# A change to a kernel

A Trainium2 kernel in raw Bass. Each change is traced through the code before it is run; then its result is given, and at the end why.

## The inputs

From the reference program:

~~~python
D_MODEL = 2048
BATCH = 1
SEQ = 512
DEPTH = 2
D_MIX = D_MODEL
N_GROUPS = 4
GROUP_W = D_MIX // N_GROUPS
ROPE_THETA = 500000.0
NORM_EPS = 1e-6
Q_BLOCK = 128
RW_HEAD = 64
RW_HEADS = GROUP_W // RW_HEAD
RW_DECAY_LORA = 32
RW_A_LORA = 32
RW_V_LORA = 32
RW_GN_EPS = 64e-5
RW_COLS = 3 * GROUP_W + RW_DECAY_LORA + RW_A_LORA
ML_HEADS = 4
ML_HEAD = GROUP_W // ML_HEADS
ML_CONV = 4
ML_CHUNK = 64
ML_COLS = 4 * GROUP_W + 2 * ML_HEADS
MLA_HEADS = 4
MLA_V = GROUP_W // MLA_HEADS
MLA_NOPE = 128
MLA_ROPE = 64
MLA_QK = MLA_NOPE + MLA_ROPE
MLA_Q_LORA = 384
MLA_KV_LORA = 256
MLA_COLS = MLA_Q_LORA + MLA_KV_LORA + MLA_ROPE
DA_HEADS = 4
DA_V = GROUP_W // DA_HEADS
DA_QK = DA_V // 2
DA_ROT = DA_QK // 4
DA_COLS = 3 * GROUP_W
IN_WIDTHS = (D_MIX, RW_COLS, ML_COLS, MLA_COLS, DA_COLS)
N_IN = sum(IN_WIDTHS)
kernel_name = 'hybrid_rwkv7_mlstm_mla_diffattn_parallel_heads'
~~~

The reference program's inputs, by name, type and shape:

~~~text
x: float32 [1, 512, 2048]
norm_g: float32 [2, 2048]
w_in: float32 [2, 2048, 7944]
w_out: float32 [2, 2048, 2048]
branch_beta: float32 [2, 4]
rw_mu: float32 [2, 1600]
rw_w0: float32 [2, 512]
rw_w_up: float32 [2, 32, 512]
rw_a0: float32 [2, 512]
rw_a_up: float32 [2, 32, 512]
rw_v0: float32 [1, 512]
rw_v_dn: float32 [1, 512, 32]
rw_v_up: float32 [1, 32, 512]
rw_k_k: float32 [2, 512]
rw_k_a: float32 [2, 512]
rw_r_k: float32 [2, 8, 64]
rw_ln_w: float32 [2, 512]
rw_ln_b: float32 [2, 512]
ml_conv_w: float32 [2, 4, 1024]
ml_conv_b: float32 [2, 1024]
ml_i_b: float32 [2, 4]
ml_f_b: float32 [2, 4]
ml_norm_g: float32 [2, 512]
mla_q_norm_g: float32 [2, 384]
mla_kv_norm_g: float32 [2, 256]
mla_w_q_b: float32 [2, 384, 768]
mla_w_kv_b: float32 [2, 256, 1024]
mla_q_g: float32 [2, 192]
mla_k_g: float32 [2, 192]
da_q_g: float32 [2, 64]
da_k_g: float32 [2, 64]
da_lq1: float32 [2, 64]
da_lk1: float32 [2, 64]
da_lq2: float32 [2, 64]
da_lk2: float32 [2, 64]
da_sub_g: float32 [2, 128]
~~~

## The kernel

This version passes the check below. Parts that the changes do not touch are left out, as marked.

~~~python
from contextlib import ExitStack
import math
import numpy as np
import concourse.bass as bass
from concourse import mybir
F32 = mybir.dt.float32
F32R = mybir.dt.float32r
ALU = mybir.AluOpType
ACT = mybir.ActivationFunctionType
AX = mybir.AxisListType.X
P = 128
D, T, DEPTH = 2048, 512, 2
NT = T // P
KT = D // P
G = 512
EPS = 1e-6
GN_EPS = 64e-5
HEADS = 4
# ... lines 19 to 22 left out
Z0 = 0
RW0 = D
RW_COLS = 3 * G + 64
ML0 = RW0 + RW_COLS
MLA0 = ML0 + 4 * G + 8
DA0 = MLA0 + 704
N_IN = DA0 + 3 * G
# ... lines 30 to 49 stand in the diff
                  ("ml_norm_g", 4), ("mla_q_norm_g", 3), ("mla_kv_norm_g", 2), ("mla_q_g", 2),
# ... lines 51 to 54 left out
CONST = {}
# ... lines 56 to 69 left out
def constants():
# ... lines 71 to 113 left out
    for h in range(HEADS):
# ... lines 115 to 119 left out
    put("sel_u4", s4)
# ... lines 121 to 135 stand in the diff
            return ctx.enter_context(nc.sbuf_tensor(name, shape, dt))
        def sem(name):
            return ctx.enter_context(nc.semaphore(name))
        h_hi = sb("h_hi", [P, KT, T], F32R)
        h_lo = sb("h_lo", [P, KT, T], F32R)
        raw = sb("raw", [P, N_RAW, G])
        w_hi = sb("w_hi", [P, N_SPLIT, G], F32R)
        w_lo = sb("w_lo", [P, N_SPLIT, G], F32R)
# ... lines 144 to 148 left out
        stage = sb("stage", [P, 4, T])
        ARENA = 24832
        arena = sb("arena", [P, ARENA])
        def carve(at, *shape):
            n = int(np.prod(shape))
            assert at + n <= ARENA, (at, n)
            v = arena[:, at:at + n]
            if len(shape) == 2:
                v = v.rearrange("p (a b) -> p a b", a=shape[0])
            if len(shape) == 3:
                v = v.rearrange("p (a b c) -> p a b c", a=shape[0], b=shape[1])
            return v
        class Region:
            def __init__(self, at=0):
                self.at = at
# ... lines 164 to 167 left out
        def const(name, region=None, first=0):
            at, n = CONST[name]
            return (always if region is None else region)[:, at - first:at - first + n]
        ps_proj = ctx.enter_context(nc.psum_tensor("ps_proj", [P, 4, 512], F32))
        ps = ctx.enter_context(nc.psum_tensor("ps", [P, 4, 512], F32))
        p_dram = nc.dram_tensor("projected", (4 * NG, P, T), F32, kind="Internal").ap()
        y_dram = nc.dram_tensor("gated", (KT, P, T), F32, kind="Internal").ap()
# ... lines 175 to 182 stand in the diff
        half_w0, half_a0, half_v0 = small[:, 4:8], small[:, 8:12], small[:, 12:16]
# ... lines 184 to 192 left out
        lam_prod = small[:, 29:31]
# ... lines 194 to 209 stand in the diff
                nc.vector.memset(small[:, 0:60], 0.0).then_inc(s_flags, 1)
                nc.vector.memset(half_flag, 0.0).then_inc(s_flags, 1)
                nc.vector.memset(lam_init, 0.8 - 0.6).then_inc(s_flags, 1)
                nc.vector.memset(one_m_lam_init, 1.0 - (0.8 - 0.6)).then_inc(s_flags, 1)
                nc.vector.memset(rows[:], 0.0).then_inc(s_flags, 1)
                dve.wait_ge(s_flags, 6)
        rg = Region()
# ... lines 217 to 250 left out
        rg = Region()
# ... lines 252 to 256 left out
        la_p = carve(la_p_at, NT, T)
# ... lines 258 to 261 left out
        la_v = rg(NT, G)
# ... lines 263 to 265 left out
        la_pt = rg(NT, T)
# ... lines 267 to 271 left out
        cos_da, sin_da = const("cos_da", at_const, ATT_CONST[0]), const("sin_da", at_const, ATT_CONST[0])
# ... lines 273 to 285 stand in the diff
        ml_acc = rg(2, T)
        ml_sil = rg(2, T)
        ml_v = rg(NT, G)
# ... lines 289 to 309 left out
        s_x_scaled = sem("x_scaled")
# ... lines 311 to 319 stand in the diff
        s_proj_copied = sem("proj_copied")
        s_out_done = sem("out_done")
        s_out_added = sem("out_added")
        s_out_kept = sem("out_kept")
        s_x_prefetched = sem("x_prefetched")
        s_z_loaded = sem("z_loaded")
        s_z_tanh = sem("z_tanh")
        s_y_ready = sem("y_ready")
        s_y_kept = sem("y_kept")
# ... lines 329 to 416 left out
        s_da_sums = sem("da_sums")
        s_da_rs_ready = sem("da_rs_ready")
        s_da_qk_ready = sem("da_qk_ready")
        s_da_half = sem("da_half")
        s_da_osq_ready = sem("da_osq_ready")
        s_da_osum_mm = sem("da_osum_mm")
        s_da_ors_ready = sem("da_ors_ready")
# ... lines 424 to 426 left out
        s_raw_loaded = [sem(f"raw_loaded_{s}") for s in range(N_RAW)]
        s_act_order = sem("act_order")
        s_dve_order = sem("dve_order")
        s_last = sem("layer_last")
        of_layer = range(s_first.num, s_last.num + 1)
        def steps_of_weights():
# ... lines 433 to 441 stand in the diff
            raw_count[n % N_RAW] += 16 * len(pieces)
            raw_target.append(raw_count[n % N_RAW])
        with nc.Fori(0, DEPTH) as layer:
            with nc.Block() as block:
                @block.sync
                def _(sp):
# ... lines 448 to 489 left out
                    for n, (source, k, pieces) in enumerate(weight_steps):
                        if n >= N_RAW:
                            sp.wait_ge(s_raw_split, n - N_RAW + 1)
                        at = 0
                        for c0, width in pieces:
                            sp.dma_start(raw[:, n % N_RAW, at:at + width],
                                         a[source][layer, k * P:(k + 1) * P, c0:c0 + width]
                                         ).then_inc(s_raw_loaded[n % N_RAW], 16)
                            at += width
                @block.gpsimd
                def _(pool):
                    for n in range(len(weight_steps)):
                        pool.wait_ge(s_raw_loaded[n % N_RAW], raw_target[n])
                        if n >= N_SPLIT:
# ... lines 504 to 511 stand in the diff
                    mm, turn = nc.tensor.matmul, nc.tensor.transpose
                    progress = Progress()
                    def project(steps):
                        for n in steps:
                            g, k = divmod(n, KT)
                            pe.wait_ge(s_raw_split, n + 1)
                            if g == 0:
                                pe.wait_ge(s_h_split, k + 1)
                            for m in range(4):
                                if k == 0 and g:
                                    pe.wait_ge(s_proj_copied, 4 * (g - 1) + m + 1)
                                w1, w2 = w_hi[:, n % N_SPLIT, :], w_lo[:, n % N_SPLIT, :]
                                part = slice(m * P, (m + 1) * P)
                                h1, h2 = h_hi[:, k, :], h_lo[:, k, :]
                                if g in TOKEN_MAJOR:
                                    products = ((h1[:, part], w1), (h1[:, part], w2), (h2[:, part], w1))
                                else:
                                    products = ((w1[:, part], h1), (w1[:, part], h2), (w2[:, part], h1))
                                for j, (lhsT, rhs) in enumerate(products):
                                    last = mm(ps_proj[:, m, :], lhsT, rhs, start=(k == 0 and j == 0),
                                              stop=(k == KT - 1 and j == 2))
                                if k == KT - 1 and m < 3:
                                    last.then_inc(s_proj_done, 1)
# ... lines 535 to 540 stand in the diff
                    mm(ps[:, 1, 0:2], ones[0:64, :], lam_prod[0:64, :], start=True, stop=True
# ... lines 542 to 544 left out
                    for k in range(KT):
# ... lines 546 to 551 left out
                    pe.wait_ge(s_h_split, KT)
# ... lines 553 to 559 left out
                    for hp in range(4):
                        if hp:
                            pe.wait_ge(s_y_ready, hp)
# ... lines 563 to 638 left out
                        for h in range(2):
                            half = slice(64 * h, 64 * h + 64)
                            for i in range(NT):
                                j = 4 * h + i
                                pt = slice(i * P, (i + 1) * P)
# ... lines 644 to 681 left out
                        fill()
# ... lines 683 to 692 stand in the diff
                        mm(ps[:, 0, :], ones, la_sq[:, j, :], start=(j == 0), stop=(j == 2))
# ... lines 694 to 699 left out
                    for i in range(NT):
                        for j in range(2):
                            last = mm(ps[:, i, :], la_in[:, 3 + j, i * P:(i + 1) * P],
                                      la_wkv[:, j, :].rearrange("p (h c) -> p h c", h=HEADS)[:, :, P:2 * P],
                                      start=(j == 0), stop=(j == 1))
# ... lines 705 to 711 stand in the diff
                        last.then_inc(s_probs_turned, 1)
                        fill()
                        pe.wait_ge(s_probs_t_copied, NT * (n + 1))
                        for j in range(NT):
                            last = mm(ps[:, 0, j * P:T], v[:, j, h * P:(h + 1) * P], pt[:, j, j * P:T],
                                      start=(j == 0), stop=(j == NT - 1))
                        last.then_inc(s_pv_done, 1)
                    for h in range(HEADS):
                        if h:
                            pe.wait_ge(s_y_ready, 4 + h)
# ... lines 722 to 741 left out
                        for i in range(NT):
                            qs, ks = slice(i * P, (i + 1) * P), slice(0, (i + 1) * P)
                            mm(ps[:, i, ks], la_q[:, qs], la_k[:, ks], start=True, stop=False)
                            mm(ps[:, i, ks], la_qp[0:64, qs], la_kp[0:64, ks], start=False, stop=False)
# ... lines 746 to 754 stand in the diff
                        last = mm(ps[:, 3, 4 * i:4 * i + 4], ml_gt[0:36, i * P:(i + 1) * P], sel_u4[0:36, :],
# ... lines 756 to 758 left out
                    for h in range(HEADS):
                        if h:
                            pe.wait_ge(s_y_ready, 8 + h)
# ... lines 762 to 781 left out
# ... lines 782 to 789 stand in the diff
                        pe.wait_ge(s_da_squared, h + 1)
                        mm(ps[:, 0, :], bones, da_sq[:, 0, :], start=True, stop=True)
# ... lines 792 to 800 stand in the diff
                                for m in range(2):
                                    half, b = slice(64 * m, 64 * m + 64), 2 * (i % 2) + m
# ... lines 803 to 833 stand in the diff
# ... lines 834 to 837 left out
                    def evacuate(steps):
                        for g in groups_ended(steps):
                            for m in range(4):
                                if m < 3:
                                    act.wait_ge(s_proj_done, 3 * g + m + 1)
                                else:
                                    act.wait_ge(s_split_used, KT * (g + 1))
                                if g:
                                    act.wait_ge(s_stored[m], 16 * g)
# ... lines 847 to 859 stand in the diff
                        act.dma_start(y_dram[tile], yo).then_inc(s_y_kept, 16)
# ... lines 861 to 868 stand in the diff
                    nc.scalar.activation(lam2, ps[:, 1, 0:2], ACT.Exp).then_inc(s_da_lam_exp, 1)
                    act.wait_ge(s_par_ready, 1)
                    for k in range(KT):
                        act.wait_ge(s_x_turned, k + 1)
                        nc.scalar.activation(h_hi[:, k, :], ps[:, k % 4, :], ACT.Copy, scale=col("norm_g", k)).then_inc(s_h_hi_ready, 1)
                    act.dma_start(rw_const, a["const"][:, RW_CONST[0]:RW_CONST[1]]).then_inc(s_rw_first_loaded, 16)
                    act.dma_start(rw_wup[0:32, :], a["rw_w_up"][layer]).then_inc(s_rw_first_loaded, 16)
# ... lines 876 to 882 stand in the diff
                    act.dma_start(rw_v[:, 2:4, 1:T + 1], p_dram[4 * G_V + 2:4 * G_V + 4].rearrange("j p t -> p j t")).then_inc(s_rw_first_loaded, 16)
                    act.dma_start(rw_in[:, 0, 1:T + 1], p_dram[4 * G_R]).then_inc(s_rw_rk_loaded, 16)
                    act.dma_start(rw_in[:, 1, 1:T + 1], p_dram[4 * G_K]).then_inc(s_rw_rk_loaded, 16)
                    act.wait_ge(s_rw_shifted, 1)
                    nc.scalar.activation(rw_lora[0:32, 1:T + 1], rw_lora[0:32, 1:T + 1], ACT.Tanh).then_inc(s_rw_lora_tanh, 1)
                    for hp in range(4):
                        act.wait_ge(s_rw_lora_mm, hp + 1)
                        link(nc.scalar.activation(rw_t[:, 0, :], ps[:, 0, :], ACT.Tanh, scale=0.5, bias=half_w0[:, hp:hp + 1]))
                        link(nc.scalar.activation(rw_t[:, 1, :], ps[:, 1, :], ACT.Tanh, scale=0.5, bias=half_a0[:, hp:hp + 1]))
                        nc.scalar.activation(rw_t[:, 2, :], ps[:, 2, :], ACT.Tanh, scale=0.5, bias=half_v0[:, hp:hp + 1]).then_inc(s_rw_sig_tanh, 1)
# ... lines 893 to 896 left out
                        nc.scalar.activation(rw_wi, rw_c, ACT.Exp, scale=-1.0).then_inc(s_rw_decay_exp, 1)
# ... lines 898 to 901 left out
                        if hp < 3:
                            act.dma_start(rw_in[:, 0, 1:T + 1], p_dram[4 * G_R + hp + 1]).then_inc(s_rw_rk_loaded, 16)
                            act.dma_start(rw_in[:, 1, 1:T + 1], p_dram[4 * G_K + hp + 1]).then_inc(s_rw_rk_loaded, 16)
                        nc.scalar.activation(rw_abv[:, :, :, 0:64], ps[:, 0, :].rearrange("p (i h k) -> p i h k", i=NT, h=2), ACT.Copy).then_inc(s_rw_turned_copied, 1)
                        nc.scalar.activation(rw_bnT, ps[:, 1, :].rearrange("p (i c) -> p i c", i=NT), ACT.Copy).then_inc(s_rw_turned_copied, 1)
# ... lines 907 to 913 left out
                        for h in range(2):
                            nc.scalar.activation(rw_x[:, 4 * h:4 * h + 4, :], ps[:, h, :].rearrange("p (i c) -> p i c", i=NT), ACT.Copy).then_inc(s_rw_x_ready, 1)
                        for h in range(2):
                            nc.scalar.activation(rw_abv[:, :, h, 64:P], ps[:, 2 + h, 0:256].rearrange("p (i c) -> p i c", i=NT), ACT.Copy).then_inc(s_rw_x_ready, 1)
# ... lines 918 to 921 left out
                        for h in range(2):
                            act.wait_ge(s_rw_pu_mm, 2 * hp + h + 1)
                            nc.scalar.activation(rw_pu[:, 4 * h:4 * h + 4, :], ps[:, h, :].rearrange("p (i c) -> p i c", i=NT), ACT.Copy).then_inc(s_rw_pu_ready, 1)
                        fill()
                        act.wait_ge(s_rw_local, hp + 1)
                        for q in range(2):
                            nc.scalar.activation(rw_st[:, 1 + q:NCH + 1:2, :], ps[:, q, :].rearrange("p (i s c) -> p i s c", i=NT, s=2)[:, :, 1, :], ACT.Copy).then_inc(s_rw_h_copied, 1)
# ... lines 929 to 934 left out
# ... lines 935 to 948 stand in the diff
                    act.dma_start(la_pe[0:64, :], p_dram[KPE, 0:64]).then_inc(s_la_loaded, 16)
# ... lines 950 to 952 left out
                    link(nc.scalar.activation(la_rs[:, 0, :], ps[:, 0, :], ACT.Ln, scale=1.0 / 384, bias=EPS))
                    link(nc.scalar.activation(la_rs[:, 1, :], ps[:, 1, :], ACT.Ln, scale=1.0 / 256, bias=EPS))
                    nc.scalar.activation(la_rs, la_rs, ACT.Exp, scale=-0.5).then_inc(s_la_rs_ready, 1)
                    fill()
                    for i in range(NT):
                        act.wait_ge(s_la_v_mm, i + 1)
                        nc.scalar.activation(la_v[:, i, :], ps[:, i, :], ACT.Copy).then_inc(s_la_v_copied, 1)
                    fill()
                    def copy_turned(n, pt):
                        act.wait_ge(s_probs_turned, n + 1)
                        for j in range(NT):
                            nc.scalar.activation(pt[:, j, j * P:T], ps[:, j, j * P:T], ACT.Copy).then_inc(s_probs_t_copied, 1)
                        fill()
                    for h in range(HEADS):
# ... lines 967 to 972 left out
                        nc.scalar.activation(la_k, ps[:, 2, :], ACT.Copy, scale=col("mla_k_g")).then_inc(s_la_heads_copied, 1)
# ... lines 974 to 977 left out
                        nc.scalar.activation(la_rs, la_rs, ACT.Exp, scale=-0.5).then_inc(s_la_heads_rs, 1)
                        fill()
                        act.wait_ge(s_row_max, h + 1)
                        for i in range(NT):
                            nc.scalar.activation(la_p[:, i, 0:(i + 1) * P], ps[:, i, 0:(i + 1) * P], ACT.Exp, scale=192.0 ** -0.5, bias=la_mx[:, i:i + 1], accum_out=la_sum[:, i:i + 1]).then_inc(s_probs_exp, 1)
                        fill(2)
                        copy_turned(h, la_pt)
                        gate(4 + h, 8 + h, la_z, la_e, la_yo)
# ... lines 986 to 993 stand in the diff
                    act.dma_start(ml_v, p_dram[4 * G_MLV:4 * G_MLV + 4].rearrange("j p t -> p j t")).then_inc(s_ml_first_loaded, 16)
                    for h in range(HEADS):
                        act.dma_start(ml_in[:, 0, 3:T + 3], p_dram[4 * G_MLQ + h]).then_inc(s_ml_qk_loaded, 16)
                        act.dma_start(ml_in[:, 1, 3:T + 3], p_dram[4 * G_MLK + h]).then_inc(s_ml_qk_loaded, 16)
                        act.dma_start(ml_o, p_dram[4 * G_MLO + h]).then_inc(s_ml_qk_loaded, 16)
# ... lines 999 to 1003 left out
                        nc.scalar.activation(ml_sil, ml_acc, ACT.Tanh, scale=0.5).then_inc(s_ml_conv_tanh, 1)
                        act.wait_ge(s_ml_qk_loaded, 48 * (h + 1))
                        nc.scalar.activation(ml_oe, ml_o, ACT.Tanh, scale=0.5).then_inc(s_ml_o_tanh, 1)
# ... lines 1007 to 1009 left out
                        for i in range(NT):
                            nc.scalar.activation(ml_w[:, i, i * P:T], ml_w[:, i, i * P:T], ACT.Exp, scale=-1.0).then_inc(s_ml_w_exp, 1)
# ... lines 1012 to 1015 left out
# ... lines 1016 to 1023 stand in the diff
                        act.dma_start(da_in[:, 0, :], p_dram[4 * G_DAQ + h]).then_inc(s_da_loaded, 16)
                        act.dma_start(da_in[:, 1, :], p_dram[4 * G_DAK + h]).then_inc(s_da_loaded, 16)
                        act.wait_ge(s_da_loaded, 32 * (h + 1))
# ... lines 1027 to 1032 stand in the diff
                            act.wait_ge(s_da_row_max, 2 * h + half + 1)
                            for b in range(4):
                                i = 2 * half + b // 2
                                nc.scalar.activation(da_p[:, b, 0:(i + 1) * P], ps[:, b, 0:(i + 1) * P], ACT.Exp, scale=64.0 ** -0.5, bias=da_mx[:, b:b + 1], accum_out=da_sum[:, b:b + 1]).then_inc(s_da_probs_exp, 1)
                        copy_turned(HEADS + h, da_pt)
                        act.wait_ge(s_pv_done, HEADS + h + 1)
# ... lines 1039 to 1056 stand in the diff
                    counts = [0]
# ... lines 1058 to 1062 left out
                    MUL, ADD, SUB, MAX, MIN = ALU.mult, ALU.add, ALU.subtract, ALU.max, ALU.min
# ... lines 1064 to 1071 stand in the diff
                    dve.wait_ge(s_params_loaded, 16 * N_PARAM_DMAS)
# ... lines 1073 to 1084 left out
                    v.tensor_tensor(neg_lam, neg_lam, lam_init, SUB).then_inc(s_small_ready, 1)
                    dve.wait_ge(s_x_mean, 1)
                    for i in range(NT):
                        v.tensor_scalar(x_tok[:, i, :], x_tok[:, i, :], rs_x[:, i:i + 1], None, MUL).then_inc(s_x_scaled, 1)
                    for k in range(KT):
                        dve.wait_ge(s_h_hi_ready, k + 1)
                        v.scalar_tensor_tensor(out=h_lo[:, k, :], in0=ps[:, k % 4, :], scalar=col("norm_g", k), in1=h_hi[:, k, :].bitcast(F32), op0=MUL, op1=SUB).then_inc(s_h_split, 1)
# ... lines 1092 to 1258 left out
                    for h in range(HEADS):
# ... lines 1260 to 1278 left out
                        v.scalar_tensor_tensor(out=ml_acc, in0=ml_sil, scalar=1.0, in1=ml_acc, op0=ADD, op1=MUL).then_inc(s_ml_qk_ready, 1)
# ... lines 1280 to 1295 left out
                        dve.wait_ge(s_ml_h_rs, h + 1)
# ... lines 1297 to 1302 stand in the diff
                        wide_sin, wide_cos = (t[:, None, :].to_broadcast([P, 2, T]) for t in (sin_da, cos_da))
                        link(v.tensor_tensor(da_qk, ps[:, 2:4, :], wide_sin, MUL))
                        link(v.tensor_tensor(da_g, da_g, wide_cos, MUL))
# ... lines 1306 to 1312 stand in the diff
                            link(v.reciprocal(da_sum, da_sum))
                            link(v.tensor_scalar(da_sum[:, 1:4:2], da_sum[:, 1:4:2], neg_lam, None, MUL))
                            for i in (2 * f, 2 * f + 1):
                                b, ks = 2 * (i % 2), slice(0, (i + 1) * P)
                                link(v.tensor_scalar(da_a[:, i, ks], da_p[:, b, ks], da_sum[:, b:b + 1], None, MUL))
                                ins = v.scalar_tensor_tensor(out=da_a[:, i, ks], in0=da_p[:, b + 1, ks], scalar=da_sum[:, b + 1:b + 2], in1=da_a[:, i, ks], op0=MUL, op1=ADD)
                                if i % 2:
# ... lines 1320 to 1344 stand in the diff
        "ml_f_b", "ml_norm_g", "mla_q_norm_g", "mla_kv_norm_g", "mla_w_q_b", "mla_w_kv_b", "mla_q_g", "mla_k_g",
        "da_q_g", "da_k_g", "da_lq1", "da_lk1", "da_lq2", "da_lk2", "da_sub_g"]
_OUT = ((1, T, D), "float32")
# ... lines 1348 to 1361 left out
~~~

## The check

Each version is built for the chip and then run in the instruction-level simulator with its race detector on. The run must end, and the outputs must be finite and agree with the reference within bounds. A version can fail by a data race, a semaphore race, a deadlock, NaN or inf, wrong values, a read of memory that it has not written, or a refusal by the build. The simulator fills memory that was never written with NaN and refuses most reads of bytes that still belong to an earlier tile.

## Change 1, to the kernel above

~~~diff
--- before.py
+++ after.py
@@ -30,20 +30,23 @@
 PIECES = (
     [[(RW0 + j * G, G)] for j in range(3)]
     + [[(MLA0 + 512, 256), (RW0 + 3 * G, P), (ML0 + 4 * G, P)]]
-    + [[(Z0 + j * G, G)] for j in range(4)]
-    + [[(MLA0, G)]]
+    + [[(Z0, G)], [(MLA0, G)], [(Z0 + 2 * G, G)]]
     + [[(ML0 + j * G, G)] for j in range(4)]
+    + [[(Z0 + G, G)]]
     + [[(DA0 + j * G, G)] for j in range(3)]
+    + [[(Z0 + 3 * G, G)]]
 )
-(G_R, G_K, G_V, G_MISC, G_Z, G_LAT, G_MLQ, G_MLK, G_MLV, G_MLO, G_DAQ, G_DAK, G_DAV) = (
-    0, 1, 2, 3, 4, 8, 9, 10, 11, 12, 13, 14, 15)
+(G_R, G_K, G_V, G_MISC, G_Z_RW, G_LAT, G_Z_LA, G_MLQ, G_MLK, G_MLV, G_MLO, G_Z_ML, G_DAQ, G_DAK, G_DAV, G_Z_DA) = range(16)
 NG = len(PIECES)
 TOKEN_MAJOR = (G_MLV, G_DAV)
 KV1, KPE, LORA, GATES = (4 * G_MISC + j for j in range(4))
 STEPS = NG * KT
-OUT_STEPS = 4 * KT
+EARLY_K, LATE_K = 12, 4
+EARLY, LATE = 4 * EARLY_K, 4 * LATE_K
+HI_FIRST, HI_LAST = 4 * KT, STEPS + EARLY + 4
 N_RAW, N_SPLIT = 6, 4
 N_PARAM_DMAS = 32
+FILL = dict(da_sums=3, da_scores=2, da_half=3, da_osq=1, da_gate=1)
 ROWS, _at = {}, 0
 for _name, _n in (("rw_mu", 13), ("rw_w0", 4), ("rw_a0", 4), ("rw_v0", 4), ("rw_k_k", 4), ("rw_k_a", 4),
                   ("rw_r_k", 4), ("rw_ln_w", 4), ("rw_ln_b", 4), ("ml_conv_w", 32), ("ml_conv_b", 8),
@@ -121,15 +124,21 @@
     put("pass", np.ones((P, T)))
     return c
 class Progress:
-    def __init__(self):
-        self.done = 0
+    def __init__(self, first=0, end=STEPS):
+        self.done, self.end = first, end
     def ahead(self, n):
-        first, self.done = self.done, min(STEPS, self.done + n)
+        first, self.done = self.done, min(self.end, self.done + n)
         return range(first, self.done)
+    def rest(self):
+        return self.ahead(self.end - self.done)
     def through(self, group):
         return self.ahead(max(0, (group + 1) * KT - self.done))
 def groups_ended(steps):
     return [n // KT for n in steps if n % KT == KT - 1]
+def early_ended(steps):
+    return [(n - STEPS) // EARLY_K for n in steps if (n - STEPS) % EARLY_K == EARLY_K - 1]
+def z_tile(tile):
+    return 4 * (G_Z_RW, G_Z_ML, G_Z_LA, G_Z_DA)[tile // 4] + tile % 4
 def build(nc, a, out):
     with ExitStack() as ctx:
         def sb(name, shape, dt=F32):
@@ -175,8 +184,7 @@
         x_dram = out[0].rearrange("(i p) d -> p i d", p=P)
         ident, ones, bones = const("ident"), const("ones"), const("bones")
         eps_col, gn_eps_col = const("eps")[:, 0:1], const("eps")[:, 1:2]
-        x_tok = carve(0, NT, D)
-        y_all = carve(NT * D, KT, T)
+        x_tok = carve(ARENA - NT * D, NT, D)
         def col(name, j=0):
             return par[:, ROWS[name] + j:ROWS[name] + j + 1]
         beta = small[:, 0:4]
@@ -194,16 +202,15 @@
         half_flag = small[:, 60:61]
         lam_init = small[:, 61:62]
         one_m_lam_init = small[:, 62:63]
-        s_setup, s_setup_x, s_setup_out, s_flags = sem("setup_loaded"), sem("x_loaded"), sem("x_kept"), sem("flags_set")
+        s_setup, s_setup_out, s_flags = sem("setup_loaded"), sem("x_kept"), sem("flags_set")
+        s_setup_x = [sem(f"x_loaded_{i}") for i in range(NT)]
         with nc.Block() as block:
             @block.sync
             def _(sp):
-                sp.dma_start(x_tok, a["x"][0].rearrange("(i p) d -> p i d", p=P)).then_inc(s_setup_x, 16)
                 sp.dma_start(always[:], a["const"][:, 0:ALWAYS]).then_inc(s_setup, 16)
-                sp.wait_ge(s_setup_x, 16)
-                sp.dma_start(x_dram, x_tok).then_inc(s_setup_out, 16)
-                sp.wait_ge(s_setup_out, 16)
-                sp.wait_ge(s_setup, 16)
+                for i in range(NT):
+                    sp.dma_start(x_tok[:, i, :], a["x"][0, i * P:(i + 1) * P, :]).then_inc(s_setup_x[i], 16)
+                sp.dma_start(out[0], a["x"][0]).then_inc(s_setup_out, 16)
             @block.vector
             def _(dve):
                 nc.vector.memset(v_first[:], 0.0).then_inc(s_flags, 1)
@@ -273,13 +280,16 @@
         rg = Region(ATT_CONST[1] - ATT_CONST[0])
         da_in = rg(2, T)
         da_v = rg(NT, G)
-        da_sq, da_g, da_qk, da_rs = rg(2, T), rg(2, T), rg(2, T), rg(2, T)
+        da_sq, da_g, da_rs = rg(2, T), rg(2, T), rg(2, T)
+        da_p_at = rg.at
         da_p = rg(4, T)
+        da_qk = carve(da_p_at, 2, T)
         da_a = rg(NT, T)
         da_pt = rg(NT, T)
-        da_o, da_osq, da_ors = rg(T), rg(T), rg(T)
+        da_o, da_osq, da_ors = da_in[:, 0, :], da_sq[:, 0, :], da_sq[:, 1, :]
         da_z, da_yo, da_e = rg(T), rg(T), rg(T)
         da_mx, da_sum = rg(4), rg(4)
+        assert rg.at <= ARENA - NT * D, rg.at
         rg = Region()
         ml_const = rg(ML_CONST[1] - ML_CONST[0])
         ml_in = rg(2, T + 3)
@@ -311,9 +321,10 @@
         s_x_turned = sem("x_turned")
         s_h_split = sem("h_split")
         s_hi_split = sem("hi_split")
+        s_hi_by_act = sem("hi_by_act")
         s_y_hi_ready = sem("y_hi_ready")
         s_y_split = sem("y_split")
-        s_y_loaded = sem("y_loaded")
+        s_y_loaded = [sem(f"y_loaded_{m}") for m in range(4)]
         s_raw_split = sem("raw_split")
         s_split_used = sem("split_used")
         s_proj_done = sem("proj_done")
@@ -433,9 +444,10 @@
             for g, pieces in enumerate(PIECES):
                 for k in range(KT):
                     yield "w_in", k, pieces
-            for n in range(4):
-                for k in range(KT):
-                    yield "w_out", k, [(n * G, G)]
+            for part in (range(EARLY_K), range(EARLY_K, KT)):
+                for n in range(4):
+                    for k in part:
+                        yield "w_out", k, [(n * G, G)]
         weight_steps = list(steps_of_weights())
         raw_count, raw_target = [0] * N_RAW, []
         for n, (_, _, pieces) in enumerate(weight_steps):
@@ -504,8 +516,11 @@
                             pool.wait_ge(s_split_used, n - N_SPLIT + 1)
                         src = raw[:, n % N_RAW, :]
                         hi, lo = w_hi[:, n % N_SPLIT, :], w_lo[:, n % N_SPLIT, :]
-                        nc.gpsimd.tensor_scalar(hi, src, 1.0, None, ALU.mult).then_inc(s_hi_split, 1)
-                        pool.wait_ge(s_hi_split, n + 1)
+                        if HI_FIRST <= n < HI_LAST:
+                            nc.gpsimd.tensor_scalar(hi, src, 1.0, None, ALU.mult).then_inc(s_hi_split, 1)
+                            pool.wait_ge(s_hi_split, n - HI_FIRST + 1)
+                        else:
+                            pool.wait_ge(s_hi_by_act, n + 1 if n < HI_FIRST else n + 1 - (HI_LAST - HI_FIRST))
                         nc.gpsimd.tensor_tensor(lo, src, hi.bitcast(F32), ALU.subtract).then_inc(s_raw_split, 1)
                 @block.tensor
                 def _(pe):
@@ -535,6 +550,7 @@
                             last.then_inc(s_split_used, 1)
                     def fill(n=1):
                         project(progress.ahead(n))
+                    pe.wait_ge(s_setup, 16)
                     pe.wait_ge(s_params_loaded, 16 * N_PARAM_DMAS)
                     turn(ps[:, 0, 0:P], rows[:, :], ident).then_inc(s_params_turned, 1)
                     pe.wait_ge(s_lam_ready, 1)
@@ -683,10 +699,10 @@
                         pe.wait_ge(s_rw_centred, hp + 1)
                         mm(ps[:, 1, :], bones, rw_sq, start=True, stop=True).then_inc(s_rw_var, 1)
                         if hp == 0:
-                            project(progress.through(G_Z))
+                            project(progress.through(G_Z_RW))
                         else:
                             fill()
-                    project(progress.through(G_LAT))
+                    project(progress.through(G_Z_LA))
                     pe.wait_ge(s_y_ready, 4)
                     pe.wait_ge(s_la_squared, 1)
                     for j in range(3):
@@ -705,7 +721,7 @@
                         last.then_inc(s_la_v_mm, 1)
                     fill()
                     pe.wait_ge(s_la_v_copied, NT)
-                    def turn_probs(n, probs, pt, v, h):
+                    def turn_probs(n, probs, pt, v, h, fill):
                         for j in range(NT):
                             for i in range(j, NT):
                                 last = turn(ps[:, j, i * P:(i + 1) * P], probs[:, i, j * P:(j + 1) * P], ident)
@@ -746,9 +762,9 @@
                             mm(ps[:, i, qs], ident, neg, start=False, stop=True).then_inc(s_scores_mm, 1)
                         fill(2)
                         pe.wait_ge(s_probs_ready, h + 1)
-                        turn_probs(h, la_p, la_pt, la_v, h)
-                        fill()
-                    project(progress.through(G_MLO))
+                        turn_probs(h, la_p, la_pt, la_v, h, fill)
+                        fill()
+                    project(progress.through(G_Z_ML))
                     pe.wait_ge(s_y_ready, 8)
                     pe.wait_ge(s_ml_gates, 1)
                     for i in range(NT):
@@ -782,8 +798,32 @@
                         pe.wait_ge(s_ml_h_sq, h + 1)
                         mm(ps[:, 2, :], ones, ml_sq, start=True, stop=True).then_inc(s_ml_h_sum, 1)
                         fill()
-                    project(progress.through(G_DAV))
+                    project(progress.rest())
                     pe.wait_ge(s_y_ready, 12)
+                    early = Progress(STEPS, STEPS + EARLY)
+                    def out_product(n, k, bank, first, last_k):
+                        pe.wait_ge(s_raw_split, n + 1)
+                        w1, w2 = w_hi[:, n % N_SPLIT, :], w_lo[:, n % N_SPLIT, :]
+                        for i in range(NT):
+                            if first:
+                                yield i
+                            y1, y2 = h_hi[:, k, i * P:(i + 1) * P], h_lo[:, k, i * P:(i + 1) * P]
+                            for j, (lhsT, rhs) in enumerate(((y1, w1), (y1, w2), (y2, w1))):
+                                last = mm(bank[:, i, :], lhsT, rhs, start=(first and j == 0),
+                                          stop=(last_k and j == 2))
+                            if last_k and i < 3:
+                                last.then_inc(s_out_done, 1)
+                        last.then_inc(s_split_used, 1)
+                    def fill_out(n=1):
+                        for s in early.ahead(n):
+                            c, k = divmod(s - STEPS, EARLY_K)
+                            if c == 0:
+                                pe.wait_ge(s_y_split, k + 1)
+                            for i in out_product(s, k, ps_proj, k == 0, k == EARLY_K - 1):
+                                if c:
+                                    pe.wait_ge(s_out_added, 4 * (c - 1) + i + 1)
+                                else:
+                                    pe.wait_ge(s_proj_copied, 4 * NG)
                     for h in range(HEADS):
                         if h:
                             pe.wait_ge(s_y_ready, 12 + h)
@@ -792,9 +832,11 @@
                         mm(ps[:, 1, :], bones, da_sq[:, 1, :], start=True, stop=True)
                         mm(ps[:, 2, :], rot_da, da_g[:, 0, :], start=True, stop=True)
                         mm(ps[:, 3, :], rot_da, da_g[:, 1, :], start=True, stop=True).then_inc(s_da_sums, 1)
+                        fill_out(FILL["da_sums"])
                         pe.wait_ge(s_da_qk_ready, h + 1)
                         for f in range(2):
                             if f:
+                                fill_out(FILL["da_scores"])
                                 pe.wait_ge(s_da_probs_exp, 8 * h + 4)
                             for i in (2 * f, 2 * f + 1):
                                 qs, ks = slice(i * P, (i + 1) * P), slice(0, (i + 1) * P)
@@ -803,31 +845,22 @@
                                     mm(ps[:, b, ks], da_g[half, 0, qs], da_g[half, 1, ks], start=True, stop=False)
                                     last = mm(ps[:, b, qs], ident, neg, start=False, stop=True)
                             last.then_inc(s_da_scores_mm, 1)
+                        fill_out(FILL["da_half"])
                         pe.wait_ge(s_da_half, 2 * h + 2)
-                        turn_probs(HEADS + h, da_a, da_pt, da_v, h)
+                        turn_probs(HEADS + h, da_a, da_pt, da_v, h, fill_out)
+                        fill_out(FILL["da_osq"])
                         pe.wait_ge(s_da_osq_ready, h + 1)
                         mm(ps[:, 1, :], ones, da_osq, start=True, stop=True).then_inc(s_da_osum_mm, 1)
-                    for n in range(STEPS, STEPS + OUT_STEPS):
-                        g, k = divmod(n - STEPS, KT)
-                        bank = (ps, ps_proj)[g % 2]
-                        pe.wait_ge(s_raw_split, n + 1)
-                        if g == 0:
-                            pe.wait_ge(s_y_split, k + 1)
-                        if n == STEPS:
-                            pe.wait_ge(s_y_ready, KT)
-                        if g == 1 and k == 0:
-                            pe.wait_ge(s_proj_copied, 4 * NG)
-                        for i in range(NT):
-                            if g > 1 and k == 0:
-                                pe.wait_ge(s_out_added, 4 * (g - 2) + i + 1)
-                            w1, w2 = w_hi[:, n % N_SPLIT, :], w_lo[:, n % N_SPLIT, :]
-                            y1, y2 = h_hi[:, k, i * P:(i + 1) * P], h_lo[:, k, i * P:(i + 1) * P]
-                            for j, (lhsT, rhs) in enumerate(((y1, w1), (y1, w2), (y2, w1))):
-                                last = mm(bank[:, i, :], lhsT, rhs, start=(k == 0 and j == 0),
-                                          stop=(k == KT - 1 and j == 2))
-                            if k == KT - 1 and i < 3:
-                                last.then_inc(s_out_done, 1)
-                        last.then_inc(s_split_used, 1)
+                        fill_out(FILL["da_gate"] if h < HEADS - 1 else EARLY)
+                    for c in range(4):
+                        bank = (ps, ps_proj)[c % 2]
+                        for k in range(EARLY_K, KT):
+                            s = STEPS + EARLY + c * LATE_K + k - EARLY_K
+                            if c == 0:
+                                pe.wait_ge(s_y_split, k + 1)
+                            for i in out_product(s, k, bank, k == EARLY_K, k == KT - 1):
+                                if c:
+                                    pe.wait_ge(s_out_added, (13 if c == 1 else 4 * c + 9) + i)
                 @block.scalar
                 def _(act):
                     progress, counts = Progress(), [0]
@@ -847,13 +880,19 @@
                                 nc.scalar.activation(stage[:, m, :], ps_proj[:, m, :], ACT.Copy).then_inc(s_proj_copied, 1)
                                 act.wait_ge(s_proj_copied, 4 * g + m + 1)
                                 act.dma_start(p_dram[4 * g + m], stage[:, m, :]).then_inc(s_stored[m], 16)
+                    def high_part(n):
+                        act.wait_ge(s_raw_loaded[n % N_RAW], raw_target[n])
+                        if n >= N_SPLIT:
+                            act.wait_ge(s_split_used, n - N_SPLIT + 1)
+                        nc.scalar.activation(w_hi[:, n % N_SPLIT, :], raw[:, n % N_RAW, :], ACT.Copy
+                                             ).then_inc(s_hi_by_act, 1)
                     def fill(n=1):
                         evacuate(progress.ahead(n))
                     def wait_stored(g):
                         for m in range(4):
                             act.wait_ge(s_stored[m], 16 * (g + 1))
                     def gate(n, tile, z, e, yo):
-                        act.dma_start(z, p_dram[4 * G_Z + tile]).then_inc(s_z_loaded, 16)
+                        act.dma_start(z, p_dram[z_tile(tile)]).then_inc(s_z_loaded, 16)
                         act.wait_ge(s_z_loaded, 16 * (n + 1))
                         nc.scalar.activation(e, z, ACT.Tanh, scale=0.5).then_inc(s_z_tanh, 1)
                         act.wait_ge(s_y_ready, n + 1)
@@ -861,8 +900,9 @@
                     def rstd(dst, src, n, eps):
                         link(nc.scalar.activation(dst, src, ACT.Ln, scale=1.0 / n, bias=eps))
                         return nc.scalar.activation(dst, dst, ACT.Exp, scale=-0.5)
-                    junk = carve(NT * D, D)
+                    junk = carve(0, D)
                     for i in range(NT):
+                        act.wait_ge(s_setup_x[i], 16)
                         link(nc.scalar.activation(junk, x_tok[:, i, :], ACT.Square, accum_out=ms[:, i:i + 1]))
                     rstd(rs_x, ms, D, EPS).then_inc(s_x_mean, 1)
                     act.wait_ge(s_da_lam_mm, 1)
@@ -876,7 +916,11 @@
                     act.dma_start(rw_wup[32:64, :], a["rw_a_up"][layer]).then_inc(s_rw_first_loaded, 16)
                     act.dma_start(rw_vup[0:32, :], a["rw_v_up"][0]).then_inc(s_rw_first_loaded, 16)
                     act.dma_start(rw_vdn, a["rw_v_dn"][0].rearrange("(k p) r -> p k r", p=P)).then_inc(s_rw_first_loaded, 16)
-                    evacuate(progress.through(G_MISC))
+                    for n in range(HI_FIRST + 3):
+                        if n < HI_FIRST:
+                            high_part(n)
+                        if n > KT and n % KT == 2:
+                            evacuate(progress.ahead(KT))
                     wait_stored(G_MISC)
                     act.dma_start(rw_lora[0:64, 1:T + 1], p_dram[LORA, 0:64]).then_inc(s_rw_first_loaded, 16)
                     act.dma_start(rw_v[:, 0:2, 1:T + 1], p_dram[4 * G_V:4 * G_V + 2].rearrange("j p t -> p j t")).then_inc(s_rw_first_loaded, 16)
@@ -935,14 +979,14 @@
                         act.wait_ge(s_rw_var, hp + 1)
                         rstd(rw_nr, ps[:, 1, :], 64, GN_EPS).then_inc(s_rw_rstd, 1)
                         if hp == 0:
-                            evacuate(progress.through(G_Z))
-                            wait_stored(G_Z)
+                            evacuate(progress.through(G_Z_RW))
+                            wait_stored(G_Z_RW)
                         else:
                             fill()
                         gate(hp, hp, rw_z, rw_e, rw_yo)
                     act.wait_ge(s_y_kept, 16 * 4)
-                    evacuate(progress.through(G_LAT))
-                    wait_stored(G_LAT)
+                    evacuate(progress.through(G_Z_LA))
+                    wait_stored(G_Z_LA)
                     act.dma_start(at_const, a["const"][:, ATT_CONST[0]:ATT_CONST[1]]).then_inc(s_la_loaded, 16)
                     act.dma_start(la_in[:, 0:4, :], p_dram[4 * G_LAT:4 * G_LAT + 4].rearrange("j p t -> p j t")).then_inc(s_la_loaded, 16)
                     act.dma_start(la_in[:, 4, :], p_dram[KV1]).then_inc(s_la_loaded, 16)
@@ -986,8 +1030,8 @@
                         fill()
                     act.wait_ge(s_y_kept, 16 * 8)
                     act.dma_start(ml_const, a["const"][:, ML_CONST[0]:ML_CONST[1]]).then_inc(s_ml_first_loaded, 16)
-                    evacuate(progress.through(G_MLO))
-                    wait_stored(G_MLO)
+                    evacuate(progress.through(G_Z_ML))
+                    wait_stored(G_Z_ML)
                     act.wait_ge(s_ml_cleared, 1)
                     act.dma_start(ml_gate[0:4, :], p_dram[GATES, 0:4]).then_inc(s_ml_first_loaded, 16)
                     act.dma_start(ml_gate[32:36, :], p_dram[GATES, 4:8]).then_inc(s_ml_first_loaded, 16)
@@ -1016,8 +1060,10 @@
                         fill()
                         gate(8 + h, 4 + h, ml_z, ml_e, ml_yo)
                     act.wait_ge(s_y_kept, 16 * 12)
-                    evacuate(progress.through(G_DAV))
-                    wait_stored(G_DAV)
+                    evacuate(progress.rest())
+                    wait_stored(NG - 1)
+                    act.wait_ge(s_setup_out, 16)
+                    act.dma_start(x_tok, x_dram).then_inc(s_x_prefetched, 16)
                     act.dma_start(at_const, a["const"][:, ATT_CONST[0]:ATT_CONST[1]]).then_inc(s_da_first_loaded, 16)
                     act.dma_start(da_v, p_dram[4 * G_DAV:4 * G_DAV + 4].rearrange("j p t -> p j t")).then_inc(s_da_first_loaded, 16)
                     for h in range(HEADS):
@@ -1027,6 +1073,17 @@
                         link(nc.scalar.activation(da_sq, da_in, ACT.Square))
                         link(nc.scalar.activation(da_g[:, 0, :], da_in[:, 0, :], ACT.Copy, scale=col("da_q_g")))
                         nc.scalar.activation(da_g[:, 1, :], da_in[:, 1, :], ACT.Copy, scale=col("da_k_g")).then_inc(s_da_squared, 1)
+                        if h == 0:
+                            act.wait_ge(s_split_used, STEPS)
+                            for k in range(EARLY_K + 4):
+                                if k >= 4:
+                                    act.wait_ge(s_y_loaded[k % 4], 16 * (k // 4))
+                                    nc.scalar.activation(h_hi[:, k - 4, :], stage[:, k % 4, :], ACT.Copy
+                                                         ).then_inc(s_y_hi_ready, 1)
+                                if k < EARLY_K:
+                                    if k >= 4:
+                                        act.wait_ge(s_y_split, k - 3)
+                                    act.dma_start(stage[:, k % 4, :], y_dram[k]).then_inc(s_y_loaded[k % 4], 16)
                         act.wait_ge(s_da_sums, h + 1)
                         rstd(da_rs, ps[:, 0:2, :], 64, EPS).then_inc(s_da_rs_ready, 1)
                         for half in range(2):
@@ -1039,18 +1096,17 @@
                         nc.scalar.activation(da_osq, ps[:, 0, :], ACT.Square).then_inc(s_da_osq_ready, 1)
                         act.wait_ge(s_da_osum_mm, h + 1)
                         rstd(da_ors, ps[:, 1, :], P, EPS).then_inc(s_da_ors_ready, 1)
-                        gate(12 + h, 12 + h, da_z, da_e, da_yo)
-                    act.wait_ge(s_y_kept, 16 * KT)
-                    for j in range(4):
-                        act.dma_start(y_all[:, 4 * j:4 * j + 4, :], y_dram[4 * j:4 * j + 4].rearrange("j p t -> p j t")).then_inc(s_y_loaded, 16)
-                    act.dma_start(x_tok, x_dram).then_inc(s_x_prefetched, 16)
-                    act.wait_ge(s_y_loaded, 64)
-                    act.wait_ge(s_split_used, STEPS)
-                    for k in range(KT):
-                        nc.scalar.activation(h_hi[:, k, :], y_all[:, k, :], ACT.Copy).then_inc(s_y_hi_ready, 1)
-                    for g in range(4):
-                        act.wait_ge(s_out_added, 4 * (g + 1))
-                        act.dma_start(x_dram[:, :, g * G:(g + 1) * G], x_tok[:, :, g * G:(g + 1) * G]).then_inc(s_out_kept, 16)
+                        act.dma_start(da_z, p_dram[z_tile(12 + h)]).then_inc(s_z_loaded, 16)
+                        act.wait_ge(s_z_loaded, 16 * (12 + h + 1))
+                        nc.scalar.activation(da_e, da_z, ACT.Tanh, scale=0.5).then_inc(s_z_tanh, 1)
+                        act.wait_ge(s_y_ready, 12 + h + 1)
+                        nc.scalar.activation(h_hi[:, EARLY_K + h, :], da_yo, ACT.Copy).then_inc(s_y_hi_ready, 1)
+                    for n in range(HI_LAST, STEPS + EARLY + LATE):
+                        high_part(n)
+                    for c in range(4):
+                        act.wait_ge(s_out_added, 16 + 4 * (c + 1))
+                        act.dma_start(x_dram[:, :, c * G:(c + 1) * G], x_tok[:, :, c * G:(c + 1) * G]
+                                      ).then_inc(s_out_kept, 16)
                     act.wait_ge(s_out_kept, 64)
                 @block.vector
                 def _(dve):
@@ -1064,8 +1120,10 @@
                     def gate(n, j, z, e, yo, y):
                         dve.wait_ge(s_z_tanh, n + 1)
                         link(v.scalar_tensor_tensor(out=e, in0=e, scalar=1.0, in1=z, op0=ADD, op1=MUL))
-                        if n:
+                        if 0 < n <= EARLY_K:
                             dve.wait_ge(s_y_kept, 16 * n)
+                        if n > EARLY_K:
+                            dve.wait_ge(s_y_split, n)
                         v.scalar_tensor_tensor(out=yo, in0=y, scalar=half_beta[:, j:j + 1], in1=e, op0=MUL, op1=MUL
                                                ).then_inc(s_y_ready, 1)
                         dve.wait_ge(s_y_ready, n + 1)
@@ -1297,6 +1355,26 @@
                         link(v.scalar_tensor_tensor(out=ml_h, in0=ml_h, scalar=half_ml_g[:, h:h + 1], in1=ml_rs, op0=MUL, op1=MUL))
                         link(v.scalar_tensor_tensor(out=ml_h, in0=ml_oe, scalar=1.0, in1=ml_h, op0=ADD, op1=MUL))
                         gate(8 + h, 1, ml_z, ml_e, ml_yo, ml_h)
+                    def split_y(k, y):
+                        dve.wait_ge(s_y_hi_ready, k + 1)
+                        v.tensor_tensor(h_lo[:, k, :], y, h_hi[:, k, :].bitcast(F32), SUB).then_inc(s_y_split, 1)
+                    def add_out(c, bank, steps):
+                        for i in range(NT):
+                            if i < 3:
+                                dve.wait_ge(s_out_done, 3 * taken[0] + i + 1)
+                            else:
+                                dve.wait_ge(s_split_used, steps)
+                            part = x_tok[:, i, c * G:(c + 1) * G]
+                            v.tensor_tensor(part, part, bank[:, i, :], ADD).then_inc(s_out_added, 1)
+                        taken[0] += 1
+                    def fill_out(n=1):
+                        for c in early_ended(early.ahead(n)):
+                            if c == 0:
+                                dve.wait_ge(s_x_prefetched, 16)
+                            add_out(c, ps_proj, STEPS + EARLY_K * (c + 1))
+                    for k in range(EARLY_K):
+                        split_y(k, stage[:, k % 4, :])
+                    early, taken = Progress(STEPS, STEPS + EARLY), [0]
                     dve.wait_ge(s_da_first_loaded, 32)
                     for h in range(HEADS):
                         dve.wait_ge(s_da_sums, h + 1)
@@ -1306,7 +1384,10 @@
                         link(v.tensor_tensor(da_g, da_g, da_qk, ADD))
                         dve.wait_ge(s_da_rs_ready, h + 1)
                         v.tensor_tensor(da_g, da_g, da_rs, MUL).then_inc(s_da_qk_ready, 1)
+                        fill_out(FILL["da_sums"])
                         for f in range(2):
+                            if f:
+                                fill_out(FILL["da_scores"])
                             dve.wait_ge(s_da_scores_mm, 2 * h + f + 1)
                             row_maxima(da_mx, [(b, 2 * f + b // 2) for b in range(4)], 64.0 ** -0.5).then_inc(s_da_row_max, 1)
                             dve.wait_ge(s_da_probs_exp, 8 * h + 4 * f + 4)
@@ -1320,25 +1401,19 @@
                                     ins.then_inc(s_da_half, 1)
                                 else:
                                     link(ins)
+                        fill_out(FILL["da_half"])
+                        fill_out()
                         dve.wait_ge(s_da_ors_ready, h + 1)
                         link(v.scalar_tensor_tensor(out=da_o, in0=ps[:, 0, :], scalar=sub_gain, in1=da_ors, op0=MUL, op1=MUL))
                         gate(12 + h, 3, da_z, da_e, da_yo, da_o)
+                        split_y(EARLY_K + h, da_yo)
+                        fill_out(FILL["da_osq"])
+                        fill_out(FILL["da_gate"] if h < HEADS - 1 else EARLY)
                     link(v.memset(half_flag, 0.5))
                     link(v.memset(lam_init, 0.8 - 0.6 * math.exp(-0.3)))
                     link(v.memset(one_m_lam_init, 1.0 - (0.8 - 0.6 * math.exp(-0.3))))
-                    for k in range(KT):
-                        dve.wait_ge(s_y_hi_ready, k + 1)
-                        v.tensor_tensor(h_lo[:, k, :], y_all[:, k, :], h_hi[:, k, :].bitcast(F32), SUB).then_inc(s_y_split, 1)
-                    dve.wait_ge(s_x_prefetched, 16)
-                    for g in range(4):
-                        bank = (ps, ps_proj)[g % 2]
-                        for i in range(NT):
-                            if i < 3:
-                                dve.wait_ge(s_out_done, 3 * g + i + 1)
-                            else:
-                                dve.wait_ge(s_split_used, STEPS + KT * (g + 1))
-                            part = x_tok[:, i, g * G:(g + 1) * G]
-                            v.tensor_tensor(part, part, bank[:, i, :], ADD).then_inc(s_out_added, 1)
+                    for c in range(4):
+                        add_out(c, (ps, ps_proj)[c % 2], STEPS + EARLY + LATE_K * (c + 1))
             nc.all_engine_barrier(sems_to_clear=of_layer)
 _INS = ["x", "norm_g", "w_in", "w_out", "branch_beta", "rw_mu", "rw_w0", "rw_w_up", "rw_a0", "rw_a_up", "rw_v0",
         "rw_v_dn", "rw_v_up", "rw_k_k", "rw_k_a", "rw_r_k", "rw_ln_w", "rw_ln_b", "ml_conv_w", "ml_conv_b", "ml_i_b",
~~~

### Trace

1. The hunks, in order.
- PIECES and group names: the z groups move to 4, 6, 11 and 15. EARLY=48, LATE=16, HI_FIRST=64, HI_LAST=256+48+4=308.
- Progress gets a first step and an end; `early_ended` and `z_tile` are new.
- x_tok moves to arena 16640..24831; y_all goes.
- Setup: four x loads, a DRAM copy x to out, `s_setup_x` becomes a list.
- DA region: da_qk overlays da_p; da_o overlays da_in; da_osq and da_ors overlay da_sq.
- Semaphores: `s_hi_by_act`, and `s_y_loaded[4]`.
- w_out order: k 0..11 for four columns, then k 12..15.
- Pool: the high part is Pool's only for 64 <= n < 308.
- PE: a setup wait, new `through` targets, early output products in ps_proj during DA, late ones in ps/ps_proj.
- ACT: `high_part`, y loads through stage, h_hi written directly from da_yo, final stores.
- DVE: new gate waits, `split_y`, `add_out`, `fill_out`.

2. Groups. The widths count 3+1+3+4+1+3+1=16, as do the names. `z_tile(8)` gives 4*G_Z_LA=24, group 6, columns Z0+2G, which are tiles 8..11. `z_tile(4)` gives group 11, Z0+G. `z_tile(15)` gives 4*15+3=63. Each z group is evacuated and stored before its gates (`wait_stored(G_Z_RW)`, `G_Z_LA`, `G_Z_ML`, `NG - 1`). This closes.

3. Setup. Does ACT read x_tok early? `act.wait_ge(s_setup_x[i], 16)` precedes each Square. Constants on PE: `pe.wait_ge(s_setup, 16)`. The DRAM copy into out is read only after `act.wait_ge(s_setup_out, 16)`. junk at 0..2047 does not meet x_tok at 16640. In layer 1, x_tok still holds the sums of layer 0. Closed on the printed lines.

4. Arena in DA. Printed sizes sum to 1024+2048+3072+2048+2048+2048+1536+8=13832 words, so the constants may take 2808 words. Their widths are in left-out lines; the assert tests it. The total cannot be formed here.

5. Weight split, first trips. ACT runs `high_part(0..63)`. At n=18 it has needed split_used>=15, then evacuates group 0, which needs split_used 16. Can PE reach 16? Step 15 needs raw_split 16, whose high part (n=15) is already issued. Step 16 on PE waits for proj_copied, which this evacuation gives. The evacuations come at n=18, 34, 50, 66: 64 steps, the former `through(G_MISC)`. Raw slot reuse waits for raw_split, which follows hi_by_act. Closed.

6. Middle and last trips. Pool at n=64 waits for s_hi_split>=1. At n=308 it waits for hi_by_act >= 309-244=65, ACT's 65th increment. The last is n=319, 76 = 64+12. No off-by-one.

7. y loads. For k=4: wait s_y_loaded[0]>=16, write h_hi[0], wait s_y_split>=1, reload stage slot 0. For k=11: the slot-3 load of tile 7 needs 16*2=32, and it is that slot's second load. s_y_split>=k-3 says DVE has read tile k-4, and that split followed ACT's own read. h_hi overwrite: `act.wait_ge(s_split_used, STEPS)`. Stage is free after `wait_stored(NG - 1)`. y_dram tiles 0..11 are complete after y_kept 192. Closed.

8. Overlays. da_qk is read before s_da_qk_ready; ACT writes da_p only after row maxima, which follow the scores. da_o is overwritten by the next head's da_in load only after ACT's `act.wait_ge(s_y_ready, 12 + h + 1)`. da_osq is read by PE before osum_mm, and da_ors by DVE before y_ready. da_yo at n=13 waits s_y_split>=13, meaning tile 12 is split and hence copied by ACT. Closed.

9. Early fills. Per head PE takes 3+2+3+1+1+1=11 steps: 33 after three heads. Head 3 takes 10, to 43, and the last call takes steps 43..47. Column 0 ends at step 11, in head 1's da_sums fill; step 12 waits for out_added, and DVE adds in its matching fill after s_da_qk_ready, which needs only work already issued. Column 1 ends at 23 (head 2, steps 22..24), column 2 at 35 (head 3, steps 33..35). No cycle appears. Column 3 ends at 47, added by DVE's last fill.

10. Late products. c=0 uses `ps`. What frees ps? In head 3 the users are: ACT reads ps[:, 1, :] for `rstd(da_ors, ps[:, 1, :], P, EPS)`, and DVE reads ps[:, 0, :] for `da_o`, after s_da_ors_ready. PE after `.then_inc(s_da_osum_mm, 1)` runs `fill_out(... EARLY)`: steps 43..47 lie inside column 3 (36..47), where `first` is false, so they wait only for raw_split.
Then at c=0, k=12 the wait is `pe.wait_ge(s_y_split, k + 1)`, i.e. 13, which DVE's head 0 split gives. `if c:` is false, so the yielded i gets no wait. `out_product` waits for raw_split 305. Next comes `mm(bank[:, 0, :], ..., start=True)`.

11. Could raw_split 305 carry the order? Step 304 is below HI_LAST=308, so Pool makes both parts and waits for raw_loaded and split_used 301; SP waits for raw_split 299. None of these follows DVE's or ACT's head 3 reads. The wait that could is s_y_split>=16, at k=15, three steps after bank 0 was overwritten. The removed block had `pe.wait_ge(s_y_ready, KT)` at n==STEPS, and nothing of the new code takes its place.

12. Result: PE writes ps[:, 0, :] and ps[:, 1, :] at k=12 unordered with DVE's `da_o` read of bank 0 and ACT's Ln read of bank 1. Five fill steps, 60 matmuls, stand between and probably make PE later in time, but that is elapsed time, not an order. The Trainium skill's page on PSUM states that two engines on one bank and quadrant must be kept apart by semaphores, since the chip does not arbitrate.

13. Remaining: c=1 on ps_proj waits 13+i, the early column 3 adds; c=2 waits 17+i, c=3 waits 21+i, both right. Final stores wait 16+4(c+1). High parts 308..319 wait split_used 305..316, which PE supplies. DVE reads ps after out_done or split_used. All close.

14. Weighing: the only fault found is the missing order before the first late product, present on every schedule as a missing dependency and met near the end of layer 0. The race detector should report a PSUM race on ps between the tensor engine's write and the head 3 readers. The residual doubt is whether the detector judges by order or by time.

Verdict before the run: it fails with a data race (chance of passing: 10 in 100).

### Result

The version failed with a data race.

~~~text
PsumBankConflict: PSUM bank conflict (core 0): PE WRITE(ps) and the earlier DVE READ(ps) both use PSUM bank 4, partitions 0-31, and nothing orders them: the earlier instruction is DVE instruction #795 and engine PE is only synchronized with DVE instructions through #794.
Prior Instruction I-12775 : DVE TensorScalarPtr wait:S[da_ors_ready]>=4 out=[dt.float32@arena_set+2368:[[24832, 128], [1, 512]]] in=[dt.float32@ps_set:[[2048, 128], [1, 512]], dt.float32@small_set+28:[[64, 128], [1, 1]], dt.float32@arena_set+5952:[[24832, 128], [1, 512]]] op0=AluOpType.mult reverse0=False op1=AluOpType.mult reverse1=False apply_transpose=False is_tensor_scalar_addr=False is_scalar_tensor_tensor=True is_tensor_tensor_scan=False negate_second_output=False  update:S[dve_order]++1
Current Instruction I-9634 :  PE Matmult wait:S[raw_split]>=305 out=[dt.float32@ps_set:[[2048, 128], [1, 512]]] in=[dt.float32r@w_hi_set:[[2048, 128], [1, 512]], dt.float32r@h_hi_set+6144:[[8192, 128], [1, 128]]] start_tensor_calc=True stop_tensor_calc=False tile_size=(128, 128) tile_position=(0, 0) 
~~~

## Trying a fix

Steps 10 to 12 found it: PE's write waiting only for raw_split>=305 is the first late product, and DVE #795 is head 3's `da_o` read of bank 4, `ps[:, 0, :]`. The removed `pe.wait_ge(s_y_ready, KT)` must return before the late columns.

~~~diff
--- before.py
+++ after.py
@@ -853,4 +853,5 @@
                         mm(ps[:, 1, :], ones, da_osq, start=True, stop=True).then_inc(s_da_osum_mm, 1)
                         fill_out(FILL["da_gate"] if h < HEADS - 1 else EARLY)
+                    pe.wait_ge(s_y_ready, KT)
                     for c in range(4):
                         bank = (ps, ps_proj)[c % 2]
~~~

The sixteenth `s_y_ready` comes from head 3's gate, after DVE's `da_o` read, which itself waited for ACT's Ln read of bank 1. No cycle arises: head 3's gate needs only PE work issued before the wait, and column 3's adds are not awaited there. Later columns wait 13+i, 17+i and 21+i. The remaining risk is a fault hidden in the late tail or in layer 1, which the failed run never reached. Chance of passing: 88 in 100.

The patched version passed the check.

The run confirms that one wait removes the conflict; the patched version was not run on a chip. `raw_split>=305` is the one wait that the message prints on the write; PE also waits for `s_y_split` 13 at `k == 12`, which gives no order here. The body of `link` is left out; the message prints only the `da_o` instruction's increment of `dve_order`. The patch cures the fault. It gives up the overlap of late steps k=12 to 14 with head 3's gate. The empty `c == 0` case after `if c:` could carry the wait instead.

## Why change 1 failed

Two engines on one bank and quadrant need a semaphore order, as the Trainium skill's PSUM page states. On a chip an overlap raises an error and mostly gives the reader wrong data, and an early write spoils `da_o`; the matmuls in between are no order. Before the change the wait at `n == STEPS` put every output product on `ps` behind the last gate, and so behind both readers.

The trace in hindsight. Steps 10 and 11 decided it and hold. The step number agrees with the message: 256+48=304 is the first late step, so `raw_split` 305, and the `h_hi` offset 6144=12*512 gives k=12. The result settles the doubt that step 14 left open: the report rests on missing order, not on elapsed time. Step 12's second pair, ACT's Ln read of `ps[:, 1, :]`, is not named by the message; it follows from the printed lines, and the patched version orders it too. Step 4 left the arena total open because the constants' width is unprinted; the message's `arena_set+2368` for `da_o`, the start of `da_in`, gives 2368+13832=16200, under 16640.

To carry over. When a rewritten loop drops a wait at its first step, check what still orders its first write to each reused PSUM bank and quadrant after the last access there, read or write, by every other engine; here the waits on weights and on an earlier tile's split did not.
